# A change to a kernel

A Trainium2 kernel in Tile. Each change is traced through the code before it is run; then its result is given, and at the end why.

## The inputs

From the reference program:

~~~python
D_MODEL = 1024
BATCH = 1
SEQ = 256
DEPTH = 2
D_FF = 2816
NORM_EPS = 1e-6
LRU_WIDTH = 512
LRU_HEADS = 8
LRU_HEAD_DIM = LRU_WIDTH // LRU_HEADS
LRU_CONV_WIDTH = 4
LRU_C = 8.0
MLA_HEADS = 8
QK_NOPE_DIM = 64
QK_ROPE_DIM = 32
V_HEAD_DIM = 64
Q_LORA_RANK = 384
KV_LORA_RANK = 256
ROPE_THETA = 10000.0
Q_BLOCK = 128
CONV_CH = 512
CONV_WIDTH = 31
N_BRANCH = 3
IN_A = 2 * LRU_WIDTH
IN_B = Q_LORA_RANK + KV_LORA_RANK + QK_ROPE_DIM
IN_C = 2 * CONV_CH
IN_G = N_BRANCH * D_MODEL
D_IN = IN_A + IN_B + IN_C + IN_G
MAX_POS_OFFSET = 4096
kernel_name = 'hybrid_rglru_mla_conformer_macaron'
~~~

The reference program's inputs, by name, type and shape:

~~~text
x: float32 [1, 256, 1024]
positions: int32 [1, 256]
ffn1_norm: float32 [2, 1024]
ffn1_w1: float32 [2, 1024, 5632]
ffn1_w2: float32 [2, 2816, 1024]
mix_norm: float32 [2, 1024]
w_in: float32 [2, 1024, 5792]
b_in: float32 [2, 5792]
lru_conv_w: float32 [2, 4, 512]
lru_conv_b: float32 [2, 512]
lru_w_gate: float32 [2, 8, 64, 128]
lru_b_gate: float32 [2, 8, 128]
lru_lambda: float32 [2, 512]
lru_w_out: float32 [2, 512, 1024]
q_norm: float32 [2, 384]
w_uq: float32 [2, 384, 768]
kv_norm: float32 [2, 256]
w_ukv: float32 [2, 256, 1024]
mla_w_o: float32 [2, 512, 1024]
conv_dw_w: float32 [2, 31, 512]
conv_dw_b: float32 [2, 512]
conv_ln_g: float32 [2, 512]
conv_ln_b: float32 [2, 512]
conv_w_out: float32 [2, 512, 1024]
conv_b_out: float32 [2, 1024]
w_out: float32 [2, 1024, 1024]
ffn2_norm: float32 [2, 1024]
ffn2_w1: float32 [2, 1024, 5632]
ffn2_w2: float32 [2, 2816, 1024]
final_norm: float32 [1024]
~~~

## The kernel

This version passes the check below.

~~~python
import heapq
import math
from contextlib import ExitStack
import numpy as np
import concourse.bass as bass
import concourse.tile as tile
from concourse import mybir
from concourse._compat import with_exitstack
F32 = mybir.dt.float32
F32R = mybir.dt.float32r
I32 = mybir.dt.int32
AF = mybir.ActivationFunctionType
ALU = mybir.AluOpType
ADD, SUB, MUL = ALU.add, ALU.subtract, ALU.mult
P = 128
S = 256
D = 1024
DEPTH = 2
D_FF = 2816
KD = D // P
NM = D_FF // P
H = 8
NOPE, ROPE, VD = 64, 32, 64
QR, KVR = 384, 256
LW = 512
CC = 512
CW = 31
NB = 8
CHUNK = NB * P
EPS = 1e-6
BIG = 1e30
LATE = 4
LN_AT = 26, 31, 36
ATT_AT = 0, 2, 4, 7, 10, 13, 16, 19, 22, 25, 28
QK_SCALE = (NOPE + ROPE) ** -0.5
B_COLS = 2 * LW
C_COLS = B_COLS + QR + KVR + ROPE
G_COLS = C_COLS + 2 * CC
W_IN_ORDER = (
    ["kv0", "kv1", "q0", "q1", "q2", "kpe"]
    + [f"c{s}{i}" for i in range(4) for s in "21"]
    + [f"xa{i}" for i in range(4)]
    + [f"ge{i}" for i in range(4)]
)
def w_in_cols(name):
    if name == "kpe":
        x = B_COLS + QR + KVR + np.arange(ROPE)
        half = ROPE // 2
        return np.concatenate([x, x[half:], x[:half], np.full(64, -1)])
    kinds = {
        "kv": B_COLS + QR, "xa": 0, "ge": LW, "c1": C_COLS, "c2": C_COLS + CC,
        "ga": G_COLS, "gb": G_COLS + D, "gc": G_COLS + 2 * D, "q": B_COLS,
    }
    for k, base in kinds.items():
        if name.startswith(k) and name[len(k):].isdigit():
            return base + P * int(name[len(k):]) + np.arange(P)
    raise KeyError(name)
def uq_cols(h):
    c = h * (NOPE + ROPE)
    nope = c + np.arange(NOPE)
    pe = c + NOPE + np.arange(ROPE)
    swp = np.concatenate([pe[ROPE // 2:], pe[:ROPE // 2]])
    return np.concatenate([nope, pe, swp] if h % 2 == 0 else [pe, swp, nope])
def kn_cols(p):
    return np.concatenate([h * (NOPE + VD) + np.arange(NOPE) for h in (2 * p, 2 * p + 1)])
V_COLS = np.concatenate([h * (NOPE + VD) + NOPE + np.arange(VD) for h in range(H)])
def opening(n, l):
    return 3 if (n, l) == ("ffn1_", 0) else 1
def plan_layer(l):
    def ffn(n):
        first = opening(n, l)
        out = [(f"{n}w1", l, k, u * NM + m) for k in range(KD) for m in range(first) for u in range(2)]
        for m in range(first, NM):
            for u in range(2):
                out += [(f"{n}w1", l, k, u * NM + m) for k in range(KD)]
        for j in range(KD):
            out += [(f"{n}w2", l, k, j) for k in range(NM)]
        return out
    def tiles(names):
        return [("w_in", l, k, n) for n in names for k in range(KD)]
    def out_proj(name):
        return [(name, l, k, j) for j in range(KD) for k in range(4)]
    out = ffn("ffn1_")
    out += [("w_in", l, k, n) for k in range(KD) for n in W_IN_ORDER[:2]]
    out += tiles([n for n in W_IN_ORDER[2:] if n != "kpe"])
    out += [("kn", l, k, p) for p in range(4) for k in range(2)]
    out += [("v", l, k, c) for k in range(2) for c in range(4)]
    out += [("lru", l, g, c) for c in range(4) for g in range(2)]
    out += [("uq", l, k, h) for h in range(H) for k in range(3)]
    out += tiles([f"ga{j}" for j in range(KD)])
    out += out_proj("lru_w_out")
    out += tiles([f"gb{j}" for j in range(KD)])
    out += tiles([f"gc{j}" for j in range(KD)])
    out += out_proj("mla_w_o")
    out += out_proj("conv_w_out")
    out += [("w_out", l, k, j) for k in range(KD) for j in range(2)]
    out += [("w_out", l, k, j) for j in range(2, KD) for k in range(KD)]
    out += ffn("ffn2_")
    return out
PLAN = [b for l in range(DEPTH) for b in plan_layer(l)]
NCH = -(-len(PLAN) // NB)
def pack_weights(inp):
    out = np.zeros((NCH, P, NB, P), np.float32)
    picked = {}
    def cols(w, c):
        got = np.zeros((w.shape[0], len(c)), np.float32)
        got[:, c >= 0] = w[:, c[c >= 0]]
        return got
    for n, (kind, l, k, m) in enumerate(PLAN):
        rows = slice(k * P, (k + 1) * P)
        if kind == "lru":
            g = inp["lru_w_gate"][l]
            b = np.zeros((P, P), np.float32)
            for i in range(2):
                b[64 * i:64 * i + 64, 64 * i:64 * i + 64] = g[2 * m + i][:, 64 * k:64 * k + 64]
        elif kind in ("w_in", "kn", "v", "uq"):
            key = (kind, l, m)
            if key not in picked:
                if kind == "w_in":
                    picked[key] = cols(inp["w_in"][l], w_in_cols(m))
                elif kind == "kn":
                    picked[key] = cols(inp["w_ukv"][l], kn_cols(m))
                elif kind == "v":
                    picked[key] = cols(inp["w_ukv"][l], V_COLS[m * P:(m + 1) * P])
                else:
                    picked[key] = cols(inp["w_uq"][l], uq_cols(m))
            b = picked[key][rows]
        else:
            b = inp[kind][l][rows, m * P:(m + 1) * P]
        out[n // NB, :, n % NB, :] = b
    return out
def small_params():
    at, n = {}, 0
    def put(name, count):
        nonlocal n
        at[name] = (n, count)
        n += count
    for l in range(DEPTH):
        put(f"g1_{l}", 8)
    put("eps", 1)
    put("eps4", 1)
    put("mean", P)
    for l in range(DEPTH):
        put(f"gm_{l}", 8)
        put(f"g2_{l}", 8)
        put(f"b_in_{l}", 46)
        put(f"cw_{l}", 16)
        put(f"cb_{l}", 4)
        put(f"bg_{l}", 8)
        put(f"lam_{l}", 4)
        put(f"gq_{l}", 3)
        put(f"gkv_{l}", 2)
        put(f"dw_{l}", 4 * CW)
        put(f"db_{l}", 4)
        put(f"lg_{l}", 4)
        put(f"lb_{l}", 4)
        put(f"cob_{l}", 8)
    put("gf", 8)
    put("freq", 1)
    put("selc", 1)
    put("sels", 1)
    put("qea", 1)
    put("qeb", 1)
    put("qoa", 1)
    put("qob", 1)
    put("ident", P)
    put("mask", 3 * P)
    put("rep", P)
    put("ones", P)
    return at, n
PAR, NPAR = small_params()
HEAD = PAR["gm_0"][0]
IN_TILES = W_IN_ORDER + [f"{g}{j}" for g in ("ga", "gb", "gc") for j in range(KD)]
TILE_AT = {n: i for i, n in enumerate(IN_TILES)}
def pack_small(inp):
    out = np.zeros((P, NPAR), np.float32)
    def put(name, a):
        c, n = PAR[name]
        out[:, c:c + n] = a
    def tiled(v):
        return np.asarray(v).reshape(-1, P).T
    for l in range(DEPTH):
        put(f"g1_{l}", tiled(inp["ffn1_norm"][l]))
        put(f"gm_{l}", tiled(inp["mix_norm"][l]))
        put(f"g2_{l}", tiled(inp["ffn2_norm"][l]))
        b = np.zeros((P, len(IN_TILES)), np.float32)
        for i, n in enumerate(IN_TILES):
            c = w_in_cols(n)
            b[c >= 0, i] = inp["b_in"][l][c[c >= 0]]
        put(f"b_in_{l}", b)
        put(f"cw_{l}", np.asarray(inp["lru_conv_w"][l]).reshape(4, 4, P).transpose(2, 1, 0).reshape(P, 16))
        put(f"cb_{l}", tiled(inp["lru_conv_b"][l]))
        bg = np.asarray(inp["lru_b_gate"][l]).reshape(H, 2, 64)
        put(f"bg_{l}", np.concatenate([tiled(bg[:, i].reshape(-1)) for i in range(2)], 1))
        put(f"lam_{l}", tiled(inp["lru_lambda"][l]))
        put(f"gq_{l}", tiled(inp["q_norm"][l]))
        put(f"gkv_{l}", tiled(inp["kv_norm"][l]))
        put(f"dw_{l}", np.asarray(inp["conv_dw_w"][l]).reshape(CW, 4, P).transpose(2, 1, 0).reshape(P, 4 * CW))
        put(f"db_{l}", tiled(inp["conv_dw_b"][l]))
        put(f"lg_{l}", tiled(inp["conv_ln_g"][l]))
        put(f"lb_{l}", tiled(inp["conv_ln_b"][l]))
        put(f"cob_{l}", tiled(inp["conv_b_out"][l]))
    put("gf", tiled(inp["final_norm"]))
    inv = np.float32(10000.0) ** (-np.arange(0, ROPE, 2, dtype=np.float32) / np.float32(ROPE))
    p = np.arange(P)
    put("freq", inv[p % 16][:, None])
    quad, first = p // 32, p % 32 < 16
    put("selc", (quad % 2 == 0).astype(np.float32)[:, None])
    put("sels", np.where(quad % 2 == 1, np.where(first, -1.0, 1.0), 0.0).astype(np.float32)[:, None])
    put("qea", np.where(p >= 64, -QK_SCALE, 0.0).astype(np.float32)[:, None])
    put("qeb", np.where(p < 64, -QK_SCALE, 0.0).astype(np.float32)[:, None])
    put("qoa", np.where(p < 64, -QK_SCALE, 0.0).astype(np.float32)[:, None])
    put("qob", np.where(p >= 64, -QK_SCALE, 0.0).astype(np.float32)[:, None])
    put("eps", np.float32(EPS))
    put("ident", np.eye(P, dtype=np.float32))
    put("ones", np.float32(1.0))
    put("mean", np.float32(-4.0 / D))
    put("eps4", np.float32(4 * EPS))
    causal = np.where(np.arange(P)[None, :] <= p[:, None], 0.0, BIG).astype(np.float32)
    put("mask", np.concatenate([causal, np.zeros((P, P), np.float32), causal], 1))
    put("rep", (p[:, None] % 32 == p[None, :] % 32).astype(np.float32))
    return out
def pack_kpe(inp):
    c = w_in_cols("kpe")[0:64]
    return np.stack([w[:, c].reshape(KD, P, 64).transpose(1, 0, 2) for w in inp["w_in"]])
class View:
    def __init__(self, buf, shape, steps=(), parts=None, apart=None):
        self.buf, self.shape, self.steps = buf, shape, steps
        self.parts = range(buf.parts) if parts is None else parts
        self.apart = buf.parts > 1 if apart is None else apart
    def _then(self, shape, step, parts=None, apart=False):
        return View(self.buf, shape, self.steps + (step,), self.parts if parts is None else parts, apart)
    def __getitem__(self, idx):
        idx = idx if isinstance(idx, tuple) else (idx,)
        shape, parts = [], None
        for d, n in enumerate(self.shape):
            i = idx[d] if d < len(idx) else slice(None)
            picked = range(n)[i]
            if d == 1 and self.apart:
                parts = [self.parts[i]] if isinstance(i, int) else self.parts[i]
            if not isinstance(i, int):
                shape.append(len(picked))
        apart = self.apart and not any(isinstance(i, int) for i in idx[:2])
        return self._then(shape, lambda a: a[idx], parts, apart)
    def flat(self):
        p, a, b = self.shape
        return self._then([p, a * b], lambda x: x.rearrange("p a b -> p (a b)"))
    def spread(self, n):
        p, a = self.shape
        return self._then([p, n, a], lambda x: x.unsqueeze(1).to_broadcast([p, n, a]))
    def stretch(self, n):
        p, a = self.shape
        return self._then([p, a, n], lambda x: x.unsqueeze(2).to_broadcast([p, a, n]))
    def cut(self, n):
        p, a = self.shape
        return self._then([p, a // n, n], lambda x: x.rearrange("p (a n) -> p a n", n=n))
    def bitcast(self, dt):
        return self._then(self.shape, lambda x: x.bitcast(dt))
    def place(self):
        a = self.buf.place()
        for step in self.steps:
            a = step(a)
        return a
    @property
    def size(self):
        return math.prod(self.shape[1:])
class Buffer:
    def __init__(self, pool, shape, dt, tag, name, parts):
        self.pool, self.shape, self.dt, self.tag, self.name, self.parts = pool, shape, dt, tag, name, parts
        self.real, self.ops, self.slot = None, [], None
    def place(self):
        if self.real is None:
            self.real = self.pool.pool.tile(self.shape, self.dt, tag=self.tag, name=self.name, bufs=self.pool.bufs)
        return self.real
class Pool:
    def __init__(self, pool, bufs, psum=False):
        self.pool, self.bufs, self.psum = pool, bufs, psum
        self.buffers = {}
    def tile(self, shape, dt, tag=None, name=None, parts=1):
        b = Buffer(self, shape, dt, tag or name, name, parts)
        self.buffers.setdefault(b.tag, []).append(b)
        return View(b, shape)
class Op:
    def __init__(self, at, engine, dma, call, cost, table):
        self.at, self.engine, self.dma, self.call, self.cost, self.table = at, engine, dma, call, cost, table
        self.before, self.after, self.buffers = set(), set(), []
        self.due, self.start, self.end = 0.0, None, None
TABLES = {
    AF.Exp: 1, AF.Tanh: 1, AF.Silu: 2, AF.Gelu_apprx_tanh: 3, AF.Sqrt: 4, AF.Sin: 5, AF.Abs_reciprocal_sqrt: 6,
}
class Program:
    SIGNAL, LOAD, SWITCH, COLD = 0.13, 2.9, 1.28, 7.5
    def __init__(self, nc):
        self.nc, self.ops, self.last, self.reads = nc, [], {}, {}
        self.pools = []
    def pool(self, pool, bufs, psum=False):
        self.pools.append(Pool(pool, bufs, psum))
        return self.pools[-1]
    def engine(self, name):
        program = self
        class Recorder:
            def __getattr__(self, method):
                return lambda *a, **k: program.record(name, method, a, k)
        return Recorder()
    def cost(self, engine, method, args, kw, out, ins):
        n = out.size if isinstance(out, View) else ins[0].size
        sbuf = all(not v.buf.pool.psum for v in ins)
        column = lambda v: isinstance(v, View) and v.size == 1
        if method == "dma_start":
            return 0.45 if engine == "scalar" else max(0.45, n * 4 * P / 360e3)
        if engine == "tensor":
            if args[1].buf.dt == mybir.dt.bfloat16:
                return n / 2400
            t = n / 2400 + (0.0133 if n < 512 else 0.018) if args[1].buf.dt == F32R else n * 4 / 2400 + 0.005
            return t * 0.6 if args[1].shape[-1] == 64 else t
        if engine == "scalar":
            t = n / 1200 + (0.093 if sbuf else 0.06) + (0.09 if "accum_out" in kw else 0)
            return t + (0.1 if column(kw.get("scale")) else 0) + (0.06 if column(kw.get("bias")) else 0)
        if engine == "gpsimd":
            return 0.15 + n * 0.0018
        if method == "tensor_scalar" and sbuf and n > 16:
            return n / 1920 + 0.08
        t = (6 if method == "reciprocal" else 1) * n / 960 + 0.069
        return t + (0.06 if sbuf and any(map(column, ins)) else 0)
    def record(self, engine, method, args, kw):
        named, rest = dict(kw), list(args)
        outs = [named.pop("out") if "out" in kw else rest.pop(0)]
        if "accum_out" in kw:
            outs.append(named.pop("accum_out"))
        ins = [v for v in rest + list(named.values()) if isinstance(v, View)]
        real_outs = [v for v in outs if isinstance(v, View)]
        if method == "matmul" and not kw["start"]:
            ins = ins + real_outs
        def call():
            put = lambda v: v.place() if isinstance(v, View) else v
            getattr(getattr(self.nc, engine), method)(*map(put, args), **{k: put(v) for k, v in kw.items()})
        table = next((TABLES[a] for a in args if isinstance(a, AF) and a in TABLES), None)
        op = Op(len(self.ops), engine, method == "dma_start", call, self.cost(engine, method, args, kw, outs[0], ins), table)
        for views, writes in ((ins, False), (real_outs, True)):
            for v in views:
                if op not in v.buf.ops[-1:]:
                    v.buf.ops.append(op)
                    op.buffers.append(v.buf)
                for p in v.parts:
                    key = (id(v.buf), p)
                    if key in self.last:
                        op.before.add(self.last[key])
                    if writes:
                        op.before |= self.reads.get(key, set())
                        self.last[key], self.reads[key] = op, set()
                    else:
                        self.reads.setdefault(key, set()).add(op)
        op.before.discard(op)
        for o in op.before:
            o.after.add(op)
        self.ops.append(op)
    def lag(self, a, b):
        if a.engine == b.engine == "tensor":
            return 0.0
        return self.LOAD if a.dma else self.SIGNAL
    def set_due(self):
        later = {o: set(o.after) for o in self.ops}
        for pool in self.pools:
            for tiles in pool.buffers.values():
                slots = []
                for b in tiles:
                    first = b.ops[0]
                    if len(slots) < pool.bufs:
                        slots.append(b)
                        continue
                    done = [i for i, o in enumerate(slots) if o.ops[-1].at < first.at]
                    i = min(done, key=lambda i: slots[i].ops[-1].at)
                    for o in slots[i].ops:
                        later[o].add(first)
                    slots[i] = b
        t = 0.0
        for o in self.ops:
            if o.engine == "tensor":
                o.due = t
                t += o.cost
        earlier = {o: [] for o in self.ops}
        for o in self.ops:
            for a in later[o]:
                earlier[a].append(o)
        missing = {o: len(later[o]) for o in self.ops}
        limit = {o: t for o in self.ops}
        front = {}
        heap = [(-t, -o.at, o) for o in self.ops if not missing[o]]
        heapq.heapify(heap)
        while heap:
            _, _, o = heapq.heappop(heap)
            if o.engine != "tensor":
                o.due = min(limit[o], front.get(o.engine, t)) - o.cost
                front[o.engine] = o.due
            for b in earlier[o]:
                limit[b] = min(limit[b], o.due - self.lag(b, o))
                missing[b] -= 1
                if not missing[b]:
                    heapq.heappush(heap, (-limit[b], -b.at, b))
    def schedule(self):
        self.set_due()
        waits = {o: len(o.before) for o in self.ops}
        ready = {o: 0.0 for o in self.ops}
        open_ops = {}
        for o in self.ops:
            open_ops.setdefault(o.engine, [])
        tensor = [o for o in self.ops if o.engine == "tensor"]
        at = 0
        free = {e: 0.0 for e in open_ops}
        table = None
        slots = {(id(p), tag): [0.0] * p.bufs for p in self.pools for tag in p.buffers}
        unplaced = {(id(p), tag): list(b) for p in self.pools for tag, b in p.buffers.items()}
        left = {id(b): len(b.ops) for p in self.pools for t in p.buffers.values() for b in t}
        ends = {}
        def openable(o):
            if o.engine != "tensor":
                open_ops[o.engine].append(o)
        def room(o):
            t = 0.0
            for b in o.buffers:
                if b.slot is None:
                    key = (id(b.pool), b.tag)
                    have = slots[key]
                    if b not in unplaced[key][:len(have)]:
                        return None
                    t = max(t, min(have))
            return t
        for o in self.ops:
            if not waits[o]:
                openable(o)
        done = 0
        while done < len(self.ops):
            best = None
            for e, ops in open_ops.items():
                if e == "tensor":
                    ops = tensor[at:at + 1]
                    if not ops or waits[ops[0]]:
                        continue
                found = []
                for o in ops:
                    r = room(o)
                    if r is not None:
                        found.append((max(r, ready[o], free[e]), o))
                if not found:
                    continue
                t = min(f[0] for f in found)
                extra = lambda o: self.SWITCH if o.table and o.table != table else 0.0
                o = min((f[1] for f in found if f[0] <= t), key=lambda o: (o.due + 2 * extra(o), o.at))
                if best is None or t < best[0]:
                    best = (t, o, extra(o) if e == "scalar" else 0.0)
            t, o, extra = best
            if o.table:
                table = o.table
            o.start = t
            o.end = t + o.cost + extra
            if o.engine == "tensor" and t < self.COLD:
                o.end += o.cost
            free[o.engine] = o.end
            done += 1
            if o.engine == "tensor":
                at += 1
            else:
                open_ops[o.engine].remove(o)
            for b in o.buffers:
                key = (id(b.pool), b.tag)
                if b.slot is None:
                    b.slot = True
                    slots[key].remove(min(slots[key]))
                    unplaced[key].remove(b)
                ends[id(b)] = max(ends.get(id(b), 0.0), o.end + self.SIGNAL)
                left[id(b)] -= 1
                if not left[id(b)]:
                    slots[key].append(ends[id(b)])
            for a in o.after:
                ready[a] = max(ready[a], o.end + self.lag(o, a))
                waits[a] -= 1
                if not waits[a]:
                    openable(a)
    def issue(self):
        self.schedule()
        for o in sorted(self.ops, key=lambda o: (o.start, o.at)):
            o.call()
@with_exitstack
def mixer_kernel(ctx: ExitStack, tc: tile.TileContext, ws, wk, xt, par, pos, out):
    program = Program(tc.nc)
    V, A, G, T, sync = (program.engine(n) for n in ("vector", "scalar", "gpsimd", "tensor", "sync"))
    def pool(name, bufs, **kw):
        p = ctx.enter_context(tc.tile_pool(name=name, bufs=bufs, **kw))
        return program.pool(p, bufs, psum="space" in kw)
    cst, two = pool("cst", 1), pool("two", 2)
    raws, wsp = pool("raws", 7), pool("wsp", 5)
    xgp, big, tmp = pool("xgp", 16), pool("big", 22), pool("tmp", 8)
    mixp, attp, ptp = pool("mixp", 1), pool("attp", 3), pool("ptp", 2)
    psp = pool("psp", 8, space=bass.MemoryType.PSUM)
    def ps():
        return psp.tile([P, 512], F32, name="ps")
    halves = {}
    def bt(name="bt"):
        rest = halves.pop(name, None)
        if rest is None:
            both = big.tile([P, 2, S], F32, tag="pair", name=name, parts=2)
            rest, halves[name] = both[:, 0, :], both[:, 1, :]
        return rest
    def tt(name="tt"):
        return tmp.tile([P, S], F32, tag="tt", name=name)
    head = cst.tile([P, KD + 1, S], F32, name="xs", parts=KD + 1)
    xs = head[:, 1:, :]
    rest = cst.tile([P, NPAR - HEAD], F32, name="par")
    post = cst.tile([P, S], I32, name="post")
    warm = cst.tile([P, 1], F32, name="warm")
    def pc(name, i=0, n=1):
        c = PAR[name][0] + i
        return head[:, 0, c:c + n] if c < HEAD else rest[:, c - HEAD:c - HEAD + n]
    def whole(name):
        return pc(name, 0, PAR[name][1])
    class Weights:
        def __init__(self):
            self.at = 0
        def fetch(self, c):
            raw = raws.tile([P, NB, P], F32, name="raw", parts=NB)
            self.h, self.l = (wsp.tile([P, NB, P], F32R, name=n, parts=NB) for n in ("wh", "wl"))
            for a, b in ((0, 4), (4, NB)) if c == 0 else ((0, NB),):
                sync.dma_start(raw[:, a:b, :], ws[c][:, a:b, :])
            n = max(1, 4 >> c)
            for i in range(n):
                cut = slice(i * NB // n, (i + 1) * NB // n)
                A.activation(self.h[:, cut, :], raw[:, cut, :], AF.Copy)
                V.tensor_tensor(self.l[:, cut, :], raw[:, cut, :], self.h[:, cut, :].bitcast(F32), op=SUB)
        def block(self, kind, l, k, m, width=1):
            c, s = divmod(self.at, NB)
            assert PLAN[self.at] == (kind, l, k, m), (PLAN[self.at], (kind, l, k, m))
            if s == 0:
                self.fetch(c)
            self.at += width
            return self.h[:, s:s + width, :].flat(), self.l[:, s:s + width, :].flat()
    W = Weights()
    def gemm(acc, key, x, first, last):
        h, lo = W.block(*key)
        xh, xl = x[:, 0, :], x[:, 1, :]
        T.matmul(acc, h, xh, start=first, stop=False)
        T.matmul(acc, h, xl, start=False, stop=False)
        T.matmul(acc, lo, xh, start=False, stop=last)
    def gemm2(acc, key, x, first, last):
        h, lo = W.block(*key)
        if first:
            T.matmul(acc, h, x.flat(), start=True, stop=False)
        T.matmul(acc[:, 0:S], lo, x[:, 0, :], start=False, stop=False)
        if not first:
            T.matmul(acc, h, x.flat(), start=False, stop=last)
    def split(src, scale=None, name="sp", pool=None):
        pool = pool or big
        both = pool.tile([P, 2, S], F32R, tag="pair", name=name, parts=2)
        h, lo = both[:, 0, :], both[:, 1, :]
        if scale is None:
            A.activation(h, src, AF.Copy)
            V.tensor_tensor(lo, src, h.bitcast(F32), op=SUB)
        else:
            A.activation(h, src, AF.Copy, scale=scale)
            V.scalar_tensor_tensor(lo, src, scale, h.bitcast(F32), op0=MUL, op1=SUB)
        return both
    def rsqrt_of(sums, dim, keep):
        v, y, t = tt("rv"), tt("ry"), tt("rt")
        V.tensor_scalar(v, sums, 1.0 / dim, EPS, op0=MUL, op1=ADD)
        A.activation(y, sums, AF.Abs_reciprocal_sqrt, bias=pc("eps"), scale=1.0 / dim)
        V.scalar_tensor_tensor(t, v, -0.5, y, op0=MUL, op1=MUL)
        V.tensor_tensor(t, t, y, op=MUL)
        V.scalar_tensor_tensor(keep, t, 1.5, y, op0=ADD, op1=MUL)
        return keep
    def sum_rows(*src):
        acc = ps()
        for i, t in enumerate(src):
            T.matmul(acc[:, :S], whole("ones"), t, start=i == 0, stop=i == len(src) - 1)
        return acc[:, :S]
    class Norm:
        def __init__(self, gain):
            self.gain, self.x, self.n, self.final = gain, [], 0, gain == "gf"
            self.sq = two.tile([P, S], F32, name="sumsq")
            self.parts = [self.sq]
        def part(self, j):
            self.x.append(split(xs[:, j, :], pc(self.gain, j), "xg", xgp))
        def add(self, j):
            if not self.final:
                self.part(j)
            self.square(j)
        def square(self, j):
            if self.n == 0:
                A.activation(warm, xs[:, j, 0:1], AF.Abs_reciprocal_sqrt, bias=pc("eps"), scale=0.0)
                A.activation(self.sq, xs[:, j, :], AF.Square)
            else:
                s = tt("sq")
                A.activation(s, xs[:, j, :], AF.Square)
                if self.final and j == KD - 1:
                    self.parts.append(s)
                else:
                    V.tensor_tensor(self.sq, self.sq, s, op=ADD)
            self.n += 1
            if self.final:
                A.activation(xs[:, j, :], xs[:, j, :], AF.Copy, scale=pc(self.gain, j))
        def finish(self):
            self.r = two.tile([P, S], F32, name="r")
            acc = ps()[:, :S]
            for i, t in enumerate(self.parts):
                T.matmul(acc, whole("mean"), t, start=i == 0, stop=i == len(self.parts) - 1)
            y, t = tt("ry"), tt("rt")
            A.activation(y, acc, AF.Abs_reciprocal_sqrt, bias=pc("eps4"), scale=-1.0)
            V.scalar_tensor_tensor(t, acc, -4 * EPS, y, op0=ADD, op1=MUL)
            V.tensor_tensor(t, t, y, op=MUL)
            V.scalar_tensor_tensor(self.r, t, 3.0, y, op0=ADD, op1=MUL)
            self.next = []
        def apply(self, j):
            t = tt("xr")
            V.tensor_tensor(t, xs[:, j, :], self.r, op=MUL)
            self.next.append(split(t, pc(self.gain, j), "xg", xgp))
        def switch(self):
            self.x = self.next
    def ffn(n, l, norm, nxt, aside=None):
        hid = []
        def fold(pair, new=tt):
            got = []
            for acc, name in zip(pair, ("s", "u")):
                t = new(name)
                A.activation(t, acc[:, S:], AF.Copy)
                V.tensor_tensor(t, acc[:, 0:S], t, op=ADD)
                got.append(t)
            return got
        def gate(m, s, u):
            y = tt("hid")
            if m < late:
                V.tensor_tensor(s, s, norm.r, op=MUL)
            A.activation(s, s, AF.Silu)
            if m < late:
                V.tensor_tensor(s, s, norm.r, op=MUL)
            V.tensor_tensor(y, u, s, op=MUL)
            hid.append(split(y, name="hid"))
        first = opening(n, l)
        late = LATE + 2 * (first - 1)
        pairs = [[ps() for u in range(2)] for m in range(first)]
        for k in range(KD):
            for m in range(first):
                for u in range(2):
                    gemm2(pairs[m][u], (f"{n}w1", l, k, u * NM + m), norm.x[k], k == 0, k == KD - 1)
        waiting = [fold(p, bt if first > 1 else tt) for p in pairs]
        for m in range(first, NM):
            pair = [ps() for u in range(2)]
            for u in range(2):
                for k in range(KD):
                    gemm2(pair[u], (f"{n}w1", l, k, u * NM + m), norm.x[k], k == 0, k == KD - 1)
                    if (m, u, k) == (first, 0, 0):
                        norm.finish()
            if m == first:
                for i in range(first):
                    gate(i, *waiting[i])
            gate(m, *fold(pair))
            if m == first:
                for j in range(KD):
                    norm.apply(j)
            if m == late - 1:
                norm.switch()
            if m == late and aside:
                aside()
        for j in range(KD):
            if nxt.final and j == KD - 1:
                acc = ps()[:, :S]
                for k in range(NM):
                    gemm(acc, (f"{n}w2", l, k, j), hid[k], k == 0, k == NM - 1)
                V.scalar_tensor_tensor(xs[:, j, :], acc, 0.5, xs[:, j, :], op0=MUL, op1=ADD)
            else:
                acc = ps()
                for k in range(NM):
                    gemm2(acc, (f"{n}w2", l, k, j), hid[k], k == 0, k == NM - 1)
                for u in range(2):
                    V.scalar_tensor_tensor(xs[:, j, :], acc[:, u * S:u * S + S], 0.5, xs[:, j, :], op0=MUL, op1=ADD)
            nxt.add(j)
    def mixer(l, norm, nxt):
        def bias(t):
            return pc(f"b_in_{l}", TILE_AT[t])
        def hbias(t):
            return hb[l][:, TILE_AT[t]:TILE_AT[t] + 1]
        def mm(t):
            acc = ps()[:, :S]
            for k in range(KD):
                gemm(acc, ("w_in", l, k, t), norm.x[k], k == 0, k == KD - 1)
            return acc
        halves.clear()
        opened = W_IN_ORDER[:2]
        accs = [ps()[:, :S] for _ in opened]
        for k in range(KD):
            for t, acc in zip(opened, accs):
                gemm(acc, ("w_in", l, k, t), norm.x[k], k == 0, k == KD - 1)
        low = {}
        def take(t, acc):
            low[t] = bt(name="low")
            V.tensor_tensor(low[t], acc, norm.r, op=MUL)
            s = bt(name="lsq")
            A.activation(s, low[t], AF.Square, bias=bias(t))
            return s
        t = W_IN_ORDER[2]
        accs.append(ps()[:, :S])
        for k in range(KD):
            gemm(accs[-1], ("w_in", l, k, t), norm.x[k], k == 0, k == KD - 1)
            if k == 0:
                norm.finish()
        sq = {t: take(t, acc) for t, acc in zip(W_IN_ORDER, accs)}
        for j in range(KD):
            norm.apply(j)
        ssk, ssq = bt(name="ssk"), bt(name="ssq")
        V.tensor_tensor(ssk, sq["kv0"], sq["kv1"], op=ADD)
        for t in W_IN_ORDER[3:5]:
            sq[t] = take(t, mm(t))
        V.tensor_tensor(ssq, sq["q0"], sq["q1"], op=ADD)
        V.tensor_tensor(ssq, ssq, sq["q2"], op=ADD)
        kw = big.tile([P, 2, S], F32, tag="pair", name="kw").flat()
        sync.dma_start(kw.cut(64), wk[l])
        V.tensor_tensor(kw.cut(64), kw.cut(64), whole(f"gm_{l}").stretch(64), op=MUL)
        acc = ps()[:, :S]
        for k in range(KD):
            e = 64 * (k % 2)
            T.matmul(acc[e:e + 64], kw[:, 64 * k:64 * k + 64], xs[:, k, :], start=k < 2, stop=k >= KD - 2)
        kp = tt("kp")
        V.tensor_tensor(kp, acc, norm.r, op=MUL)
        kr = bt(name="kr")
        V.scalar_tensor_tensor(kr, kp, bias("kpe"), rot, op0=ADD, op1=MUL)
        norm.switch()
        cin = mixp.tile([P, 4, S], F32, name="cin", parts=4)
        conv = mixp.tile([P, 4, S], F32, name="conv", parts=4)
        def tap(i, k):
            n = CW - 1 - k
            w = half_taps[l][:, i * CW + k:i * CW + k + 1]
            if n == 0:
                A.activation(conv[:, i, :], cin[:, i, :], AF.Identity, scale=w, bias=pc(f"db_{l}", i))
            else:
                y = conv[:, i, n:]
                V.scalar_tensor_tensor(y, cin[:, i, 0:S - n], w, y, op0=MUL, op1=ADD)
        normed = {}
        for i in range(4):
            acc = mm(f"c2{i}")
            z = tt("c2")
            A.activation(z, acc, AF.Tanh, bias=hbias(f"c2{i}"), scale=0.5)
            if i == 1:
                rep = ps()[:, :S]
                T.matmul(rep, whole("rep"), kr, start=True, stop=True)
                for e, rows in ((0, slice(64, 128)), (1, slice(0, 64))):
                    A.activation(kt[e][rows], rep[rows].spread(4), AF.Copy)
                rk = rsqrt_of(sum_rows(ssk), KVR, bt(name="rk"))
                rq = rsqrt_of(sum_rows(ssq), QR, bt(name="rq"))
            acc = mm(f"c1{i}")
            y = tt("c1")
            A.activation(y, acc, AF.Identity, bias=bias(f"c1{i}"))
            V.scalar_tensor_tensor(cin[:, i, :], z, 1.0, y, op0=ADD, op1=MUL)
            for k in reversed(range(CW)):
                tap(i, k)
            if i in (2, 3):
                for t, r, g in (("kv", rk, "gkv"), ("q", rq, "gq")):
                    if (t == "kv") == (i == 2):
                        for c in range(2 if t == "kv" else 3):
                            y = tt("ln")
                            V.scalar_tensor_tensor(y, low[f"{t}{c}"], bias(f"{t}{c}"), r, op0=ADD, op1=MUL)
                            normed[f"{t}{c}"] = split(y, pc(f"{g}_{l}", c), "low")
        xin = mixp.tile([P, 4, S], F32, name="xin", parts=4)
        xa, xas = [], []
        for i in range(4):
            A.activation(xin[:, i, :], mm(f"xa{i}"), AF.Identity, bias=bias(f"xa{i}"))
            t = bt(name="xa")
            A.activation(t, xin[:, i, :], AF.Identity, scale=pc(f"cw_{l}", 4 * i + 3), bias=pc(f"cb_{l}", i))
            for n in range(1, 4):
                y = t[:, n:]
                V.scalar_tensor_tensor(y, xin[:, i, 0:S - n], pc(f"cw_{l}", 4 * i + 3 - n), y, op0=MUL, op1=ADD)
            xa.append(t)
        gel = []
        for i in range(4):
            t = bt(name="gel")
            A.activation(t, mm(f"ge{i}"), AF.Gelu_apprx_tanh, bias=bias(f"ge{i}"))
            gel.append(t)
            xas.append(split(xa[i], name="xas"))
        for p in range(4):
            acc = ps()[:, :S]
            for k in range(2):
                gemm(acc, ("kn", l, k, p), normed[f"kv{k}"], k == 0, k == 1)
            A.activation(kt[0][0:64, p, :], acc[0:64], AF.Copy)
            A.activation(kt[1][64:128, p, :], acc[64:128], AF.Copy)
        va = [ps(), ps()]
        for k in range(2):
            h, lo = W.block("v", l, k, 0, width=4)
            xh, xl = (normed[f"kv{k}"][:, i, :] for i in range(2))
            for t in range(2):
                c = slice(t * P, (t + 1) * P)
                T.matmul(va[t], xh[:, c], h, start=k == 0, stop=False)
                T.matmul(va[t], xh[:, c], lo, start=False, stop=False)
                T.matmul(va[t], xl[:, c], h, start=False, stop=k == 1)
        vt = mixp.tile([P, 2, 512], F32, name="vt", parts=2)
        for t in range(2):
            A.activation(vt[:, t, :], va[t], AF.Copy)
        us = {}
        for i in range(4):
            pr, pi = ps()[:, :S], ps()[:, :S]
            gemm(pr, ("lru", l, 0, i), xas[i], True, True)
            gemm(pi, ("lru", l, 1, i), xas[i], True, True)
            tr, ti, a, tw = tt("tr"), bt(name="ti"), bt(name="a"), bt(name="tw")
            A.activation(tr, pr, AF.Tanh, bias=hg[l][:, i:i + 1], scale=0.5)
            A.activation(ti, pi, AF.Tanh, bias=hg[l][:, 4 + i:5 + i], scale=0.5)
            c = 4 * l + i
            A.activation(a, tr, AF.Exp, bias=nsp[:, c:c + 1], scale=nsp[:, c:c + 1])
            A.activation(tw, tr, AF.Tanh, bias=sp4[:, c:c + 1], scale=sp4[:, c:c + 1])
            a2 = tt("a2")
            A.activation(a2, a, AF.Square)
            V.scalar_tensor_tensor(ti, ti, 1.0, xa[i], op0=ADD, op1=MUL)
            V.scalar_tensor_tensor(tw, a2, 1.0, tw, op0=ADD, op1=MUL)
            us[i] = (a, ti, tw)
        for i in range(4):
            a, ti, tw = us[i]
            A.activation(tw, tw, AF.Sqrt, scale=0.25)
        qt = []
        for h in range(H):
            acc = ps()[:, :S]
            for k in range(3):
                gemm(acc, ("uq", l, k, h), normed[f"q{k}"], k == 0, k == 2)
            t = bt(name="qt")
            V.tensor_tensor(t, acc, qrot[h % 2], op=MUL)
            qt.append(t)
        yas = []
        def recur(i):
            a, u, s = us.pop(i)
            V.tensor_tensor(u, u, s, op=MUL)
            hs = tt("hs")
            V.tensor_tensor_scan(hs, a, u, 0.0, op0=MUL, op1=ADD)
            V.tensor_tensor(gel[i], gel[i], hs, op=MUL)
            yas.append(split(gel[i], name="ya"))
        sm, pts, os_ = {}, {}, {}
        def scores(h):
            k = kt[h % 2][:, h // 2, :]
            acc = ps()
            T.matmul(acc[:, 0:P], qt[h][:, 0:P], k[:, 0:P], start=True, stop=True)
            T.matmul(acc[:, P:3 * P], qt[h][:, P:S], k, start=True, stop=True)
            s = attp.tile([P, 3 * P], F32, tag="s", name="s")
            st = attp.tile([P, 4], F32, tag="st", name="st")
            mask = whole("mask")
            for i, c in ((0, slice(0, P)), (1, slice(P, 3 * P))):
                V.tensor_tensor_reduce(out=s[:, c], in0=acc[:, c], in1=mask[:, c], scale=1.0, scalar=3e38,
                                       op0=ADD, op1=ALU.min, accum_out=st[:, i:i + 1])
            for i, c in ((0, slice(0, P)), (1, slice(P, 3 * P))):
                A.activation(s[:, c], s[:, c], AF.Exp, bias=st[:, i:i + 1], scale=-1.0, accum_out=st[:, 2 + i:3 + i])
            sm[h] = (s, st)
        def normalise(h):
            s, st = sm[h]
            V.reciprocal(st[:, 2:4], st[:, 2:4])
            A.activation(s[:, 0:P], s[:, 0:P], AF.Copy, scale=st[:, 2:3])
            A.activation(s[:, P:3 * P], s[:, P:3 * P], AF.Copy, scale=st[:, 3:4])
        def transposes(h):
            s, _ = sm.pop(h)
            acc = ps()
            for i in range(3):
                T.transpose(acc[:, i * P:(i + 1) * P], s[:, i * P:(i + 1) * P], whole("ident"))
            t = ptp.tile([P, 3 * P], F32, tag="pt", name="ptt")
            A.activation(t, acc[:, 0:3 * P], AF.Copy)
            pts[h] = t
        def values(p):
            o = ps()[:, :S]
            pair = [(64 * e, 2 * p + e, pts.pop(2 * p + e)) for e in range(2)]
            for c, h, t in pair:
                T.matmul(o[c:c + 64], vt[:, 0, h * VD:(h + 1) * VD], t[:, 0:S], start=True, stop=False)
            for c, h, t in pair:
                T.matmul(o[c:c + 64, P:S], vt[:, 1, h * VD:(h + 1) * VD], t[:, S:3 * P], start=False, stop=True)
            os_[p] = split(o, name="o")
        step = [0]
        def attend():
            s = step[0]
            step[0] += 1
            if s < H:
                scores(s)
            if s >= 4 and s % 2 == 0:
                values((s - 4) // 2)
            if 0 <= s - 2 < H:
                transposes(s - 2)
            if s < H:
                normalise(s)
        def slot(n):
            if n in ATT_AT:
                attend()
        gates = {}
        def gate(t):
            z = bt(name="gate")
            A.activation(z, mm(t), AF.Tanh, bias=hbias(t), scale=0.5)
            gates[t] = z
        for j in range(KD):
            slot(j)
            gate(f"ga{j}")
            if j < 4:
                recur(j)
        merged = {}
        for j in range(KD):
            slot(KD + j)
            acc = ps()[:, :S]
            for k in range(4):
                gemm(acc, ("lru_w_out", l, k, j), yas[k], k == 0, k == 3)
            y = bt(name="mg")
            V.scalar_tensor_tensor(y, gates.pop(f"ga{j}"), 1.0, acc, op0=ADD, op1=MUL)
            merged[j] = y
        for j in range(KD):
            slot(2 * KD + j)
            gate(f"gb{j}")
        def sum4(x):
            a, b = tt("a"), tt("b")
            V.tensor_tensor(a, x[:, 0, :], x[:, 1, :], op=ADD)
            V.tensor_tensor(b, x[:, 2, :], x[:, 3, :], op=ADD)
            V.tensor_tensor(a, a, b, op=ADD)
            return sum_rows(a)
        ycs, sums = [], {}
        def ln1():
            m = tt("mu")
            V.tensor_scalar(m, sum4(conv), 1.0 / CC, None, op0=MUL)
            V.tensor_tensor(conv, conv, m.spread(4), op=SUB)
            A.activation(cin, conv, AF.Square)
            sums["sq"] = cin
        def ln2():
            rl = rsqrt_of(sum4(sums["sq"]), CC, bt(name="rl"))
            V.tensor_tensor(conv, conv, rl.spread(4), op=MUL)
        def ln3(i):
            z = tt("z")
            A.activation(z, conv[:, i, :], AF.Silu, bias=pc(f"lb_{l}", i), scale=pc(f"lg_{l}", i))
            ycs.append(split(z, name="yc"))
        def late(n):
            slot(n)
            if n == LN_AT[0]:
                ln1()
            if n == LN_AT[1]:
                ln2()
            if n == LN_AT[2]:
                for i in range(4):
                    ln3(i)
        for j in range(KD):
            late(3 * KD + j)
            gate(f"gc{j}")
        while step[0] < H + 3:
            attend()
        for j in range(KD):
            late(4 * KD + j)
            acc = ps()[:, :S]
            for k in range(4):
                gemm(acc, ("mla_w_o", l, k, j), os_[k], k == 0, k == 3)
            y = tt("mb")
            V.scalar_tensor_tensor(y, gates.pop(f"gb{j}"), 1.0, acc, op0=ADD, op1=MUL)
            V.tensor_tensor(merged[j], merged[j], y, op=ADD)
        ms = []
        for j in range(KD):
            acc = ps()[:, :S]
            for k in range(4):
                gemm(acc, ("conv_w_out", l, k, j), ycs[k], k == 0, k == 3)
            y = tt("mc")
            A.activation(y, acc, AF.Identity, bias=pc(f"cob_{l}", j))
            V.scalar_tensor_tensor(y, gates.pop(f"gc{j}"), 1.0, y, op0=ADD, op1=MUL)
            V.tensor_tensor(merged[j], merged[j], y, op=ADD)
            ms.append(split(merged[j], 0.5, "mg"))
        pair = [ps() for _ in range(2)]
        for k in range(KD):
            for j in range(2):
                gemm2(pair[j], ("w_out", l, k, j), ms[k], k == 0, k == KD - 1)
        for j in range(KD):
            if j < 2:
                acc = pair[j]
            else:
                acc = ps()
                for k in range(KD):
                    gemm2(acc, ("w_out", l, k, j), ms[k], k == 0, k == KD - 1)
            for u in range(2):
                V.tensor_tensor(xs[:, j, :], xs[:, j, :], acc[:, u * S:u * S + S], op=ADD)
            nxt.add(j)
    hb, hg, half_taps = [], [], []
    rot = sp4 = nsp = qrot = kt = None
    def constants():
        nonlocal rot, sp4, nsp, qrot, kt
        for l in range(DEPTH):
            t = cst.tile([P, 46], F32, name=f"hb{l}")
            V.tensor_scalar(t, whole(f"b_in_{l}"), 0.5, None, op0=MUL)
            hb.append(t)
            t = cst.tile([P, 8], F32, name=f"hg{l}")
            V.tensor_scalar(t, whole(f"bg_{l}"), 0.5, None, op0=MUL)
            hg.append(t)
            t = cst.tile([P, 4 * CW], F32, name=f"taps{l}")
            V.tensor_scalar(t, whole(f"dw_{l}"), 0.5, None, op0=MUL)
            half_taps.append(t)
        lam, z, q, sp, acc = (cst.tile([P, 8], F32, name=f"lam{i}") for i in range(5))
        for l in range(DEPTH):
            V.tensor_copy(lam[:, 4 * l:4 * l + 4], whole(f"lam_{l}"))
        V.tensor_scalar(q, lam, -1.0, None, op0=MUL)
        V.tensor_scalar(sp, q, 0.0, None, op0=ALU.max)
        V.tensor_tensor(q, q, lam, op=ALU.min)
        A.activation(z, q, AF.Exp)
        V.tensor_scalar(q, z, 2.0, None, op0=ADD)
        V.reciprocal(q, q)
        V.tensor_tensor(z, z, q, op=MUL)
        V.tensor_tensor(q, z, z, op=MUL)
        V.tensor_scalar(acc, q, 1.0 / 17, 1.0 / 15, op0=MUL, op1=ADD)
        for n in (13, 11, 9, 7, 5, 3, 1):
            V.tensor_tensor(acc, acc, q, op=MUL)
            V.tensor_scalar(acc, acc, 1.0 / n, None, op0=ADD)
        V.tensor_tensor(acc, acc, z, op=MUL)
        V.scalar_tensor_tensor(sp, acc, 2.0, sp, op0=MUL, op1=ADD)
        sp4, nsp = cst.tile([P, 8], F32, name="sp4"), cst.tile([P, 8], F32, name="nsp")
        V.tensor_scalar(sp4, sp, 4.0, None, op0=MUL)
        V.tensor_scalar(nsp, sp, -4.0, None, op0=MUL)
        rot = cst.tile([P, S], F32, name="rot")
        qrot = [cst.tile([P, S], F32, name=f"qrot{i}") for i in range(2)]
        ang, n, c = tt("ang"), tt("n"), tt("c")
        V.tensor_copy(ang, post)
        V.tensor_scalar(ang, ang, pc("freq"), None, op0=MUL)
        V.tensor_scalar(n, ang, 1.0 / (2 * math.pi), 12582912.0, op0=MUL, op1=ADD)
        V.tensor_scalar(n, n, 12582912.0, None, op0=SUB)
        c1 = 6.28125
        c2 = float(np.float32(np.round((2 * math.pi - c1) * 2 ** 20) / 2 ** 20))
        c3 = float(np.float32(2 * math.pi - c1 - c2))
        for k in (c1, c2, c3):
            V.scalar_tensor_tensor(ang, n, -k, ang, op0=MUL, op1=ADD)
        V.tensor_scalar(ang, ang, 3.1415925, -3.1415925, op0=ALU.min, op1=ALU.max)
        V.tensor_scalar(c, ang, -1.0, None, op0=MUL)
        V.tensor_tensor(c, c, ang, op=ALU.min)
        V.tensor_scalar(c, c, math.pi / 2, None, op0=ADD)
        A.activation(c, c, AF.Sin)
        A.activation(ang, ang, AF.Sin)
        V.tensor_scalar(c, c, pc("selc"), None, op0=MUL)
        V.scalar_tensor_tensor(rot, ang, pc("sels"), c, op0=MUL, op1=ADD)
        V.tensor_scalar(qrot[0], rot, pc("qea"), pc("qeb"), op0=MUL, op1=ADD)
        V.tensor_scalar(qrot[1], rot, pc("qoa"), pc("qob"), op0=MUL, op1=ADD)
        kt = [cst.tile([P, 4, S], F32, name=f"kt{i}", parts=4) for i in range(2)]
    dummy = tmp.tile([P, S], mybir.dt.bfloat16, tag="tt", name="dummy")
    V.memset(dummy, 0.0)
    idle = ps()
    for _ in range(22):
        T.matmul(idle[:, :S], dummy[:, 0:P], dummy, start=True, stop=True)
    A.dma_start(head[:, 0:2, :], xt[:, 0:2, :])
    A.dma_start(head[:, 2:4, :], xt[:, 2:4, :])
    for j in range(4, KD + 1, 2):
        n = min(j + 2, KD + 1)
        sync.dma_start(head[:, j:n, :], xt[:, j:n, :])
    sync.dma_start(rest, par)
    sync.dma_start(post, pos)
    norm = Norm("g1_0")
    for j in range(KD):
        norm.add(j)
    for l in range(DEPTH):
        mix, second = Norm(f"gm_{l}"), Norm(f"g2_{l}")
        ffn("ffn1_", l, norm, mix, constants if l == 0 else None)
        mixer(l, mix, second)
        norm = Norm(f"g1_{l + 1}" if l + 1 < DEPTH else "gf")
        ffn("ffn2_", l, second, norm)
    norm.finish()
    for j, tag in ((0, "conv"), (4, "vt")):
        y = mixp.tile([P, 4, S], F32, tag=tag, name="y", parts=4)
        for i in range(0, 4, 2):
            V.tensor_tensor(y[:, i:i + 2, :], xs[:, j + i:j + i + 2, :], norm.r.spread(2), op=MUL)
            sync.dma_start(out[:, j + i:j + i + 2, :], y[:, i:i + 2, :])
    with tc.manual_schedule():
        program.issue()
def kernel(**inputs):
    import concourse.bacc as bacc
    from concourse.bass_utils import run_bass_kernel_spmd
    inp = {k: np.asarray(v) for k, v in inputs.items()}
    x = inp["x"].reshape(S, D)
    small = pack_small(inp)
    xt = np.zeros((P, KD + 1, S), np.float32)
    xt[:, 0, :HEAD] = small[:, :HEAD]
    xt[:, 1:] = x.T.reshape(KD, P, S).transpose(1, 0, 2)
    arrays = {
        "ws": pack_weights(inp),
        "wk": pack_kpe(inp),
        "xt": xt,
        "par": np.ascontiguousarray(small[:, HEAD:]),
        "pos": np.ascontiguousarray(np.broadcast_to(inp["positions"].reshape(1, S), (P, S))),
    }
    nc = bacc.Bacc("TRN2", target_bir_lowering=False, num_devices=1)
    args = [
        nc.dram_tensor(n, a.shape, mybir.dt.from_np(a.dtype), kind="ExternalInput").ap()
        for n, a in arrays.items()
    ]
    out = nc.dram_tensor("out", (P, KD, S), F32, kind="ExternalOutput").ap()
    with tile.TileContext(nc) as tc:
        mixer_kernel(tc, *args, out)
    r = run_bass_kernel_spmd(nc, [arrays], core_ids=[0])
    got = np.asarray(r.results[0]["out"])
    return np.ascontiguousarray(got.transpose(2, 1, 0).reshape(1, S, D))
~~~

## The check

Each version is built for the chip and then run in the instruction-level simulator with its race detector on. The run must end, and the outputs must be finite and agree with the reference within bounds. A version can fail by a data race, a semaphore race, a deadlock, NaN or inf, wrong values, a read of memory that it has not written, or a refusal by the build. The simulator fills memory that was never written with NaN and refuses most reads of bytes that still belong to an earlier tile. Tile gives a tile its slot at its first write; tiles of one tag take their slots in the order in which the code first writes them, while other ready work may be reordered; a deadlock over slots is found when the kernel is built.

## Change 1, to the kernel above

~~~diff
--- before.py
+++ after.py
@@ -251,7 +251,7 @@
     def stretch(self, n):
         p, a = self.shape
         return self._then([p, a, n], lambda x: x.unsqueeze(2).to_broadcast([p, a, n]))
-    def cut(self, n):
+    def blocks(self, n):
         p, a = self.shape
         return self._then([p, a // n, n], lambda x: x.rearrange("p (a n) -> p a n", n=n))
     def bitcast(self, dt):
@@ -312,7 +312,7 @@
             if args[1].buf.dt == mybir.dt.bfloat16:
                 return n / 2400
             t = n / 2400 + (0.0133 if n < 512 else 0.018) if args[1].buf.dt == F32R else n * 4 / 2400 + 0.005
-            return t * 0.6 if args[1].shape[-1] == 64 else t
+            return t * 0.6 if 64 in (args[1].shape[0], args[1].shape[-1]) else t
         if engine == "scalar":
             t = n / 1200 + (0.093 if sbuf else 0.06) + (0.09 if "accum_out" in kw else 0)
             return t + (0.1 if column(kw.get("scale")) else 0) + (0.06 if column(kw.get("bias")) else 0)
@@ -710,8 +710,8 @@
         V.tensor_tensor(ssq, sq["q0"], sq["q1"], op=ADD)
         V.tensor_tensor(ssq, ssq, sq["q2"], op=ADD)
         kw = big.tile([P, 2, S], F32, tag="pair", name="kw").flat()
-        sync.dma_start(kw.cut(64), wk[l])
-        V.tensor_tensor(kw.cut(64), kw.cut(64), whole(f"gm_{l}").stretch(64), op=MUL)
+        sync.dma_start(kw.blocks(64), wk[l])
+        V.tensor_tensor(kw.blocks(64), kw.blocks(64), whole(f"gm_{l}").stretch(64), op=MUL)
         acc = ps()[:, :S]
         for k in range(KD):
             e = 64 * (k % 2)
@@ -847,11 +847,15 @@
             A.activation(s[:, P:3 * P], s[:, P:3 * P], AF.Copy, scale=st[:, 3:4])
         def transposes(h):
             s, _ = sm.pop(h)
-            acc = ps()
+            accs = ps(), ps()
             for i in range(3):
-                T.transpose(acc[:, i * P:(i + 1) * P], s[:, i * P:(i + 1) * P], whole("ident"))
+                for e, acc in enumerate(accs):
+                    q = slice(64 * e, 64 * e + 64)
+                    T.matmul(acc[:, 64 * i:64 * i + 64], s[q, i * P:(i + 1) * P], whole("ident")[q, q],
+                             start=True, stop=True)
             t = ptp.tile([P, 3 * P], F32, tag="pt", name="ptt")
-            A.activation(t, acc[:, 0:3 * P], AF.Copy)
+            for e, acc in enumerate(accs):
+                A.activation(t.blocks(P)[:, :, 64 * e:64 * e + 64], acc[:, 0:3 * 64].blocks(64), AF.Copy)
             pts[h] = t
         def values(p):
             o = ps()[:, :S]
~~~

### Trace

1. The hunks, in order.
- `View.cut` is renamed `blocks`, with the same body, `"p (a n) -> p a n"`.
- `cost`: the 0.6 factor now also applies when `args[1].shape[0]` is 64. This touches the planned start times only.
- The `kw` load and multiply call `blocks(64)`. Pool `big`, tag `pair`.
- `transposes(h)`: two `ps()` tiles instead of one. Six fp32 matmuls with K=64, M=128, N=64 replace three transposes. They read `s` (pool `attp`) and a 64×64 piece of `ident`. Two ScalarE copies write strided halves of `t` (pool `ptp`, tag `pt`).

2. The rename. The method `cut` was called three times, all on `kw`, and all three calls are renamed. The `cut` in `fetch` is a local, `cut = slice(i * NB // n, ...)`, and is not a method call. `blocks` unpacks `p, a = self.shape`, so each new receiver must be 2-D. `t` is `[128, 384]` and `acc[:, 0:3 * 64]` is `[128, 192]`. Both unpack.

3. The cost line. For the new matmuls `args[1]` is `s[q, ...]` with shape `[64, 128]`, so the factor applies. Other matmuls have 128 in `shape[0]`. The cost feeds `due`, `start` and the sort in `issue`. An op starts no earlier than `ready[a]`, which lies after the end of every op in `before`, so the sorted order still respects each recorded dependency.

4. What do the matmuls compute? The Trainium skill, page "TensorE: Matmul & The Clock Gate", states that a matmul gives `lhsT.T @ rhs`. Here lhsT is `s[q, i*128:(i+1)*128]` and rhs is `ident[q, q]`. So out[m, n] = sum over k in q of s[k, 128i+m] × ident[k, 64e+n] = s[64e+n, 128i+m].
- i=0, e=0: `accs[0][:, 0:64]` gets queries 0–63 of block 0, transposed.
- i=1, e=1: `accs[1][:, 64:128]` gets rows 64–127 of `s[:, 128:256]`.
- i=2, e=1: `accs[1][:, 128:192]` gets rows 64–127 of `s[:, 256:384]`.
For e=1, `ident[64:128, 64:128]` is the diagonal block of `np.eye(P)`, a 64×64 identity. Each sum has one nonzero product, and `s` is finite after Exp and normalise, since masked entries are exp of about −1e30, which is 0. The error is at most fp32 matmul rounding.

5. Does the chained index pick the right columns? `whole("ident")` is `rest[:, c - HEAD:c - HEAD + 128]`, shape `[128, 128]`. The second step `a[(q, q)]` applies to that slice, so the columns are relative to the identity's start. `rest` is written by `sync.dma_start(rest, par)`, and `record` adds that DMA to `before` through the key `(id(buf), 0)`.

6. Operand legality. Both operands start at partition 64e, which is 0 or 64, and the output starts at PSUM partition 0. The tensor page requires the row position to match where lhsT and rhs start, at 0/32/64/96, and the column position to match the output start. Row tile (0,0) or (64,0) with 128 columns satisfies this. Both operands are fp32 in SBUF, and the output is fp32 PSUM, 64 columns or 256 bytes, within one bank.

7. Bank collision between row tiles? The Trainium skill, page "PSUM — Partial Sum Buffer", warns that two TensorE writes from different row tiles of one tiling mode into one bank × quadrant at the same time collide. The e=0 and e=1 matmuls are neighbours on TensorE and may run together. Row tile 0 writes only `accs[0]` and row tile 64 writes only `accs[1]`. These are two live `[128, 512]` fp32 tiles of 2 KiB per partition, one bank each. The other neighbours are `values` or `scores` before and a `gemm` after, each writing its own `ps()` tile. A bank taken by `accs` is reused only after its earlier tile's last reader finishes. The line `accs = ps(), ps()` closes this.

8. Written-bits. Each matmul has `start=True, stop=True`. In `accs[e]` the i=1 matmul clears the bits of the whole bank but not the data, so columns 0:64 keep block 0. No matmul accumulates, and all three results survive to the copy.

9. Unwritten reads in PSUM? The copy reads `acc[:, 0:192]`. The matmuls wrote columns 0:64, 64:128 and 128:192 on all 128 partitions, since M=128. Columns 192:512 are never read.

10. The copies. `t.blocks(P)` is `[128, 3, 128]`, and `[:, :, 64e:64e+64]` is `[128, 3, 64]`. The source `.blocks(64)` is `[128, 3, 64]`, so the shapes agree. Then t[m, 128i+64e+n] = acc_e[m, 64i+n] = s[64e+n, 128i+m], the full transpose of block i as before. e=0 covers columns 0–63, 128–191 and 256–319, and e=1 covers 64–127, 192–255 and 320–383. Together they cover all 384 columns. The later dims step 128 elements inside a 384-element row, so they stay in the partition.

11. Ordering of `t`. With `parts=1`, both copies use one key. The second copy gets the first in `before`, and `values` gets the second as `self.last`. `values` reads `t[:, 0:S]` and `t[:, S:3*P]` after both in issue order, and Tile derives the waits from both writes. Each bank has ScalarE as its only reader, after its last matmul. The removed transposes carried only the dependencies on `s` and `ident`, which the matmuls record again as `ins`.

12. PSUM slots: 8 buffers. `transposes` now holds two. Live around step s of `attend`: `scores` acc 1, `values` o 1, `accs` 2, and the accumulators of neighbouring gates or projections. Each is released by a VectorE or ScalarE op that needs no later TensorE work; the copies into `t` also need a `ptp` slot.

13. `ptp` has 2 slots. s=2 writes pt0 and s=3 writes pt1. At s=4 `values(0)` is recorded before `transposes(2)` and frees both. The last, s=9, writes pt7, and s=10 runs `values(3)`. The copy for head 2 waits only on matmuls earlier in TensorE order. `room` needs one new PSUM tile per matmul, and `accs[0]` is first written before `accs[1]`, matching creation order. No cycle forms. The release of `s` in `attp` comes at the same point, now on the sixth matmul.

14. Weighing. No fault was found in the arithmetic, coverage, written-bits or slots. The riskiest new access is the pair of concurrent row-tile matmuls at partitions 0 and 64, closed by `accs = ps(), ps()` giving each its own bank. The remaining risk is small: the build's handling of the 64-row fp32 operands under the reshuffled schedule. The forecast is a pass.

Verdict before the run: it passes the check (chance of passing: 88 in 100).

### Result

The version passed the check.

## Why change 1 passed

A near version failed with a data race:

~~~text
PsumBankConflict: PSUM bank conflict (core 0): PE WRITE(ps_3512) and the earlier PE WRITE(ps_3512) both use PSUM bank 1, partitions 0-31, and nothing orders them: the earlier instruction is PE instruction #1852 and engine PE is only synchronized with PE instructions through #1801. PSUM collision: two Tensor Engine matmuls from different row tiles (stationary operands at SBUF partitions 0 and 64, tiling mode 64x128) write the same PSUM bank quadrant (partitions 0-127 and 0-127) without ordering. The PE array runs different row tiles of one tiling mode concurrently; on trn2 this is NRT error 1004 (PSUM_COLLISION) at 4 or more fp32 columns per matmul and silently wrong sums at 1-2 columns.
[cut]
~~~

From that version to this one:

~~~diff
--- before.py
+++ after.py
@@ -252,5 +252,5 @@
         p, a = self.shape
         return self._then([p, a, n], lambda x: x.unsqueeze(2).to_broadcast([p, a, n]))
-    def cut(self, n):
+    def blocks(self, n):
         p, a = self.shape
         return self._then([p, a // n, n], lambda x: x.rearrange("p (a n) -> p a n", n=n))
@@ -711,6 +711,6 @@
         V.tensor_tensor(ssq, ssq, sq["q2"], op=ADD)
         kw = big.tile([P, 2, S], F32, tag="pair", name="kw").flat()
-        sync.dma_start(kw.cut(64), wk[l])
-        V.tensor_tensor(kw.cut(64), kw.cut(64), whole(f"gm_{l}").stretch(64), op=MUL)
+        sync.dma_start(kw.blocks(64), wk[l])
+        V.tensor_tensor(kw.blocks(64), kw.blocks(64), whole(f"gm_{l}").stretch(64), op=MUL)
         acc = ps()[:, :S]
         for k in range(KD):
@@ -848,12 +848,13 @@
         def transposes(h):
             s, _ = sm.pop(h)
-            acc = ps()
+            accs = ps(), ps()
             for i in range(3):
-                for r in (0, 64):
-                    q = slice(r, r + 64)
-                    T.matmul(acc[:, i * P + r:i * P + r + 64], s[q, i * P:(i + 1) * P], whole("ident")[q, q],
+                for e, acc in enumerate(accs):
+                    q = slice(64 * e, 64 * e + 64)
+                    T.matmul(acc[:, 64 * i:64 * i + 64], s[q, i * P:(i + 1) * P], whole("ident")[q, q],
                              start=True, stop=True)
             t = ptp.tile([P, 3 * P], F32, tag="pt", name="ptt")
-            A.activation(t, acc[:, 0:3 * P], AF.Copy)
+            for e, acc in enumerate(accs):
+                A.activation(t.blocks(P)[:, :, 64 * e:64 * e + 64], acc[:, 0:3 * 64].blocks(64), AF.Copy)
             pts[h] = t
         def values(p):
~~~

The riskiest place is the pair of new matmuls in `transposes`. Their stationary operands `s[q, i * P:(i + 1) * P]` start at SBUF partitions 0 and 64, so they belong to different row tiles, and both write output partitions 0-127.

The deciding rule comes from the Trainium skill, page "PSUM — Partial Sum Buffer": different row tiles may not write one bank × quadrant at the same time. The message agrees with it. Queue order on TensorE does not keep the two apart, because the array runs them concurrently.

The near version kept `acc = ps()` and wrote `acc[:, i * P + r:i * P + r + 64]` for `r` in `(0, 64)`. The columns were disjoint, but the bank was one. The message reports two PE writes to `ps_3512` in bank 1, from stationary partitions 0 and 64, tiling mode 64x128. Its printed part names no source line, but these are the only matmuls in that version whose stationary operand starts at partition 64, so they are the pair.

`accs = ps(), ps()` gives each row tile its own 2 KiB tile, one bank each. The three writes into one tile come from one row tile. The two copies through `t.blocks(P)` restore all 384 columns. This version on the chip: not run.

The trace in hindsight. The forecast was right. Step 7 decided it: it named the row-tile collision and closed it with `accs = ps(), ps()`, the line the near version lacks. No step that carries the verdict is false, but two details are. Step 7 gives `values` or `scores` as what comes before, yet at s=9 `attend` runs neither, and a `gemm` into its own `ps()` tile precedes `transposes(7)`. Step 13 says that each matmul needs one new PSUM tile, yet only the first matmul into each of `accs` does; the other four need none. The result settles step 14's doubt about the build accepting 64-row fp32 operands, and the slot counts of steps 12 and 13: no deadlock was found. Step 7's claim that a bank is reused only after its earlier tile's last reader finishes, and step 11's claim that Tile derives waits from both copies, rested on builder behaviour outside the printed lines; the run raised no race there. Behaviour on the chip stays open.

To carry over. When a change splits a matmul or transpose into matmuls whose stationary operands start at different partitions, check that no two row tiles of one tiling mode write the same PSUM bank quadrant without ordering; giving each row tile its own PSUM bank is one way. Disjoint columns of one bank on the same output partitions do not separate them.
